# A change to a kernel

A Trainium2 kernel in Tile. Each change is traced through the code before it is run; then its result is given, and at the end why.

## The inputs

From the reference program:

~~~python
D_MODEL = 1024
BATCH = 1
SEQ = 2048
DEPTH = 2
N_MEM = 256
N_MIXERS = 2
N_A = (DEPTH + 1) // 2
N_B = DEPTH // 2
MIX_WIDTH = D_MODEL
MEM_HEADS = 4
MEM_HEAD_DIM = MIX_WIDTH // 4 // MEM_HEADS
MEM_WIDTH = MEM_HEADS * MEM_HEAD_DIM
MIXER_WIDTH = MIX_WIDTH - MEM_WIDTH
GLA_HEADS = 4
GLA_DV = MIXER_WIDTH // GLA_HEADS
GLA_DK = GLA_DV // 2
GLA_HK = GLA_HEADS * GLA_DK
GLA_GATE_RANK = 16
GLA_GATE_TAU = 16.0
GLA_CHUNK = 64
GLA_IN = 2 * GLA_HK + MIXER_WIDTH + GLA_GATE_RANK + MEM_WIDTH + MIX_WIDTH
DIL_GROUPS = ((128, 1), (512, 4), (2048, 16))
DIL_HEADS = 6
DIL_HEAD_DIM = MIXER_WIDTH // DIL_HEADS
DIL_IN = len(DIL_GROUPS) * 3 * MIXER_WIDTH + MEM_WIDTH + MIX_WIDTH
ROPE_THETA = 500000.0
ROPE_DIM = DIL_HEAD_DIM // 4
NORM_EPS = 1e-6
kernel_name = "hybrid_gla_dilated_memxattn"
_drawn_inputs = setup_inputs
def setup_inputs(seed: int = 0) -> dict:
    key = jax.random.key(seed)
    ks = jax.random.split(key, 16)
    f32 = jnp.float32
    nrm = lambda k, shape, scale: jax.random.normal(k, shape, f32) * scale
    return {
        "x": nrm(ks[0], (BATCH, SEQ, D_MODEL), 1.0),
        "mem": nrm(ks[1], (BATCH, N_MEM, D_MODEL), 1.0),
        "mem_norm_w": 1.0 + nrm(ks[2], (D_MODEL,), 0.02),
        "norm_w": 1.0 + nrm(ks[3], (DEPTH, D_MODEL), 0.02),
        "w_memkv": nrm(ks[4], (DEPTH, D_MODEL, 2 * MEM_WIDTH), D_MODEL ** -0.5),
        "w_out": nrm(ks[5], (DEPTH, MIX_WIDTH, D_MODEL), MIX_WIDTH ** -0.5),
        "w_in_a": nrm(ks[6], (N_A, D_MODEL, GLA_IN), D_MODEL ** -0.5),
        "w_gate_up": nrm(ks[7], (N_A, GLA_GATE_RANK, GLA_HK), GLA_GATE_RANK ** -0.5),
        "b_gate": nrm(ks[8], (N_A, GLA_HK), 0.1),
        "gla_norm_w": 1.0 + nrm(ks[9], (N_A, GLA_DV), 0.02),
        "w_in_b": nrm(ks[10], (N_B, D_MODEL, DIL_IN), D_MODEL ** -0.5),
        "final_norm_w": 1.0 + nrm(ks[11], (D_MODEL,), 0.02),
    }
def setup_inputs(seed=0):
    import zlib
    import numpy as np
    out = dict(_drawn_inputs(seed))
    spreads = {}
    factors = {'mem_norm_w': 8.0,
     'norm_w': 3.057,
     'b_gate': 2.872,
     'gla_norm_w': 5.984,
     'final_norm_w': 2.829}
    for name, (base, spread) in spreads.items():
        noise = np.random.default_rng([zlib.crc32(name.encode()), seed]).standard_normal(out[name].shape)
        drawn = base * np.exp(spread * noise) if base else spread * noise
        out[name] = __import__('jax').numpy.asarray(drawn.astype(out[name].dtype))
    for name, factor in factors.items():
        out[name] = (out[name] * factor).astype(out[name].dtype)
    return out
~~~

## The kernel

This version passes the check below. Parts that the changes do not touch are left out, as marked.

~~~python
import math
from contextlib import ExitStack
import concourse.bass as bass
import concourse.tile as tile
from concourse import mybir
F32 = mybir.dt.float32
F32R = mybir.dt.float32r
F16 = mybir.dt.float16
BF16 = mybir.dt.bfloat16
I32 = mybir.dt.int32
AF = mybir.ActivationFunctionType
ALU = mybir.AluOpType
AX = mybir.AxisListType
P = 128
T = 2048
D = 1024
KT = 8
NB = 16
# ... lines 19 to 31 left out
def trunk(ctx, tc, a, out):
    nc = tc.nc
    PE, V, A, G, SY = nc.tensor, nc.vector, nc.scalar, nc.gpsimd, nc.sync
    uid = [0]
    def tl(pool, shape, dt, tag):
        uid[0] += 1
        return pool.tile(shape, dt, name=f"{tag}_{uid[0]}", tag=tag)
    def pool(name, bufs=1, side="left", space=None):
# ... lines 40 to 43 left out
    ps_tr = ctx.enter_context(pool("ps_tr", 2, space=PS))
# ... lines 45 to 50 left out
    stg = ctx.enter_context(pool("stg", 1))
# ... lines 52 to 59 left out
    id16 = tl(cp, [P, P], F16, "id16")
# ... lines 61 to 80 left out
        V.tensor_scalar(out=e, in0=src, scalar1=lo, scalar2=None, op0=ALU.max)
        V.tensor_scalar(out=e.bitcast(I32), in0=e.bitcast(I32), scalar1=0x7F800000,
                        scalar2=None, op0=ALU.bitwise_and)
        V.tensor_scalar(out=dst_inv, in0=e, scalar1=1.0 / target, scalar2=None, op0=ALU.mult)
# ... lines 85 to 89 left out
    def norm_scale(raw, junk, cps, dve_sq=False):
        rm = tl(sp, [P, 2], F32, "rm")
        for i in range(2):
            hv = raw[:, 4 * i:4 * i + 4, :]
            if dve_sq and i == 1:
                V.tensor_tensor_reduce(out=junk[i], in0=hv, in1=hv, scale=1.0, scalar=0.0, op0=ALU.mult,
# ... lines 96 to 99 left out
        V.tensor_tensor(out=rb, in0=rm[:, 0:1], in1=rm[:, 1:2], op=ALU.add)
# ... lines 101 to 103 left out
        A.activation(out=s, in_=tot, func=AF.Ln, bias=tiny)
        A.activation(out=s, in_=s, func=AF.Exp, scale=-0.5, bias=lscale)
        V.tensor_scalar(out=s.bitcast(I32), in0=s.bitcast(I32), scalar1=0x7F800000, scalar2=None,
                        op0=ALU.bitwise_and)
# ... lines 108 to 110 left out
    def load_w(wt, srcs, n, invh, staging, tag, cps, dve_sq=False):
# ... lines 112 to 118 left out
        for i in range(2):
            ks = slice(4 * i, 4 * i + 4)
            A.activation(out=wt[:, 0, ks], in_=raw[:, ks], func=AF.Copy, scale=s)
            V.scalar_tensor_tensor(out=wt[:, 1, ks], in0=raw[:, ks], scalar=s, in1=wt[:, 0, ks],
                                   op0=ALU.mult, op1=ALU.subtract)
# ... lines 124 to 126 left out
    def load_w256(ap, invh, wpool, spool=None, cps=None):
        wt = tl(wpool, [P, 2, KT, 256], F16, "w")
        return wt, load_w(wt, [(0, ap)], 256, invh, spool or stg, "stg", cps or ps_tr)
    def rstd_of(ss, n, dim):
        t = tl(sp, [P, n], F32, f"rs{n}")
        A.activation(out=t, in_=ss, func=AF.Ln, scale=1.0 / dim, bias=eps)
        A.activation(out=t, in_=t, func=AF.Exp, scale=-0.5)
        return t
    def rowss(x, junkp):
        j = tl(junkp, [P, D], BF16, "e")
        ss = tl(sp, [P, 1], F32, "ss")
        A.activation(out=j, in_=x, func=AF.Square, accum_out=ss)
        return ss
    def split_T(src, n, emit):
        for k0 in range(0, n, 4):
            k1 = min(k0 + 4, n)
            t = bank(ps_tr)
            for k in range(k0, k1):
                PE.transpose(t[:, (k - k0) * P:(k - k0 + 1) * P], src[:, k * P:(k + 1) * P], ident)
            emit(k0, k1, t[:, :(k1 - k0) * P])
    def split_P(src, n, hl, pt):
        fl = hl.rearrange("p a n -> p (a n)")
        hi, lo = fl[:, :n], fl[:, n:2 * n]
        A.activation(out=hi, in_=src, func=AF.Copy)
        G.tensor_tensor(out=lo, in0=src, in1=hi, op=ALU.subtract)
# ... lines 152 to 158 left out
    def proj(o, hT, wt, c0, n):
        for k in range(KT):
            mm3(o, hT[:, 0, k, :], hT[:, 1, k, :], wt[:, 0, k, c0:c0 + n], wt[:, 1, k, c0:c0 + n],
                k == 0, k == KT - 1)
    def mem_kv(i, memT, spools):
        wk = tl(spools[0], [P, KT, 256], F32, "stg")
        SY.dma_start(wk, a["w_memkv"][i, :, 0:256].rearrange("(k p) n -> p k n", p=P))
        wv = tl(spools[1], [P, KT, 256], F32, "stg")
        SY.dma_start(wv, a["w_memkv"][i, :, 256:512].rearrange("(k p) n -> p k n", p=P))
        kv = tl(wp, [P, 4, 512], F16, "w")
        invs = []
        for j, w in ((0, wk), (1, wv)):
# ... lines 171 to 182 left out
            invs.append(inv)
            A.activation(out=kv[:, 2 * j, :], in_=t, func=AF.Copy, scale=s)
            V.scalar_tensor_tensor(out=kv[:, 2 * j + 1, :], in0=t, scalar=s, in1=kv[:, 2 * j, :],
                                   op0=ALU.mult, op1=ALU.subtract)
        SY.dma_start(kv_d[i].rearrange("j p n -> p j n"), kv)
        return invs
    def load_mem(i, pl, invs, iq, flip=False):
        kk = tl(pl, [P, 4, 256], F16, f"kk{i}")
        kl = tl(pl, [P, 4, 256], F16, f"kl{i}")
        G.memset(kl if flip else kl[64:128], 0.0)
        vm = tl(pl, [P, 2, 512], F16, f"vm{i}")
# ... lines 194 to 199 left out
        V.tensor_scalar(out=sc, in0=iq, scalar1=invs[0], scalar2=0.125 / SQ, op0=ALU.mult, op1=ALU.mult)
# ... lines 201 to 203 left out
    def split_qm(t, wk):
        q2 = tl(wk, [P, 4, 2, 64], F16, "qm")
        tv = t.rearrange("p (h d) -> p h d", h=4)
        A.activation(out=q2[:, :, 0, :], in_=tv, func=AF.Copy, scale=SQ)
        V.scalar_tensor_tensor(out=q2[:, :, 1, :], in0=tv, scalar=SQ, in1=q2[:, :, 0, :], op0=ALU.mult,
                               op1=ALU.subtract)
        return q2
    def mem_T(q2, wk):
        qmT = tl(wk, [P, 512], F16, "qmT")
        t = tl(ps_tr, [P, 1024], F16, "ps_tr")
# ... lines 214 to 217 left out
    def mem_scores(mem, qmT, wk, tg, hls):
# ... lines 219 to 222 left out
        for hh in range(2):
# ... lines 224 to 233 left out
            for jj in range(2):
                j = hh * 2 + jj
                A.activation(out=p_[:, jj * 256:(jj + 1) * 256], in_=s[:, jj * 256:(jj + 1) * 256],
                             func=AF.Exp, scale=sc, bias=m2[:, jj:jj + 1], accum_out=den[:, j:j + 1])
            hl = tl(hls[hh][0], [P, 2, 512], F16, hls[hh][1]) if isinstance(hls[hh], tuple) else hls[hh]
            ps.append(split_P(p_, 512, hl, p_.bitcast(F16).rearrange("p (a n) -> p a n", n=P)))
        return ps, den
    def mem_pv(mem, sd, om, po):
# ... lines 242 to 252 left out
                    PE.matmul(ov2[:, :, j * 64:(j + 1) * 64], pth[:, ts], vm[:, :, vs], start=m == 0,
                              stop=False)
                    PE.matmul(ov2[:, 0, j * 64:(j + 1) * 64], ptl[:, ts], vm[:, 0, vs], start=False,
                              stop=m == 1)
        V.reciprocal(den, den)
        V.tensor_scalar(out=den, in0=den, scalar1=ov, scalar2=None, op0=ALU.mult)
        A.activation(out=om, in_=o[:, 256:512], func=AF.Copy)
        V.tensor_tensor(out=om, in0=o[:, 0:256], in1=om, op=ALU.add)
        omv = om.rearrange("p (h d) -> p h d", h=4)
        V.tensor_tensor(out=omv, in0=omv, in1=den.unsqueeze(2).to_broadcast([P, 4, 64]), op=ALU.mult)
    def silu(ps, n, inv, neg, dst, wk, etag="e"):
        e = tl(wk, [P, 512], F32, etag)
        for c0 in range(0, n, 512 if len(inv) == 1 else 256):
            j = c0 // 256
            w = min(n, 512) if len(inv) == 1 else 256
            V.tensor_scalar(out=e[:, c0:c0 + w], in0=ps[:, c0:c0 + w], scalar1=neg[j], scalar2=87.0,
                            op0=ALU.mult, op1=ALU.min)
        A.activation(out=e[:, :n], in_=e[:, :n], func=AF.Exp)
        A.activation(out=e[:, :n], in_=e[:, :n], func=AF.Ln, bias=one1)
        A.activation(out=e[:, :n], in_=e[:, :n], func=AF.Exp, scale=-1.0)
        for c0 in range(0, n, 512 if len(inv) == 1 else 256):
            j = c0 // 256
            w = min(n, 512) if len(inv) == 1 else 256
            V.scalar_tensor_tensor(out=dst[:, c0:c0 + w], in0=ps[:, c0:c0 + w], scalar=inv[j],
                                   in1=e[:, c0:c0 + w], op0=ALU.mult, op1=ALU.mult)
    def neg_of(inv):
        t = col()
        V.tensor_scalar(out=t, in0=inv, scalar1=-1.0, scalar2=None, op0=ALU.mult)
        return t
    x, w_in_a, w_in_b = a["x"], a["w_in_a"], a["w_in_b"]
    hT_d = [tl(dram, [P, 2, KT, P], F16, f"hTd{b}") for b in range(NB)]
    og_d = [tl(dram, [P, 768], F32, f"ogd{b}") for b in range(NB)]
    x1_d = tl(dram, [T, D], F32, "x1d")
    o_d = [[tl(dram, [P, T], F32, f"od{h}_{g}") for g in range(3)] for h in range(6)]
    st_d = [tl(dram, [2, 3, T], F32, f"std{h}") for h in range(6)]
    f_d = [tl(dram, [4, 3, 512], F32, f"fd{h}") for h in range(6)]
    kv_d = tl(dram, [2, 4, P, 512], F16, "kvd")
    a21_d = tl(dram, [P, 2, 4, T // 2], F16, "a21d")
    s_d = {n: tl(dram, [P, 8, 2, 4, P], F16, n + "d") for n in ("S1", "S2", "S3", "S4")}
    v_d = {(hp, g, i): tl(dram, [P, 4, 2, 4, P], F16, f"vd{hp}_{g}_{i}") for hp in range(3) for g in range(3)
           for i in range(2)}
    sg_d = {h: tl(dram, [P, T], F32, f"sgd{h}") for h in range(8)}
    qm_d = [tl(dram, [P, 4, 512], F16, f"qmd{c}") for c in range(4)]
    br_d = [tl(dram, [P, 4, KT, P], F32, f"brd{c}") for c in range(4)]
    pa_ctx = ctx.enter_context(ExitStack())
    wp = pa_ctx.enter_context(pool("wpa", 5))
    ca = pa_ctx.enter_context(pool("ca", 1))
    sga = pa_ctx.enter_context(pool("sga", 1))
    cn = pa_ctx.enter_context(pool("cn", 1))
    def norm_w_scaled(i, p_, apply=True):
        nwb = tl(p_, [P, D], F32, f"nwb{i}")
        SY.dma_start(nwb, bcast_row(a["norm_w"][i], D))
        m = tl(sp, [P, 1], F32, "rm")
        V.tensor_reduce(out=m, in_=nwb, axis=AX.X, op=ALU.max, apply_absolute_value=True)
        s = tl(sp, [P, 1], F32, "ws")
        inv = col()
        pow2(s, inv, m, 2.0 ** -20, 2.0 ** 9)
        if not apply:
            s0 = col()
            V.tensor_copy(s0, s)
            return nwb, inv, s0
        V.tensor_scalar(out=nwb, in0=nwb, scalar1=s, scalar2=None, op0=ALU.mult)
        return nwb, inv
    with ExitStack() as c1:
        k1 = c1.enter_context(pool("k1", 2, "right"))
        k2 = c1.enter_context(pool("k2", 1, "right"))
        k0 = c1.enter_context(pool("k0", 1, "right"))
        w1 = c1.enter_context(pool("w1", 1, "right"))
        s1 = c1.enter_context(pool("s1", 1, "right"))
        def load_x(b):
            xt = tl(k1, [P, D], F32, "x")
            SY.dma_start(xt, x[b * P:(b + 1) * P, :])
            return xt
        def lw1(c0, n, spool, tag="stg"):
# ... lines 327 to 332 stand in the diff
            if b > 0 and b + 1 < NB:
                xts[b + 1] = load_x(b + 1)
# ... lines 335 to 340 stand in the diff
                V.scalar_tensor_tensor(out=hT[:, 1, k0:k1_, :].rearrange("p k n -> p (k n)"), in0=t,
                                       scalar=sh0, in1=hi, op0=ALU.mult, op1=ALU.subtract)
            split_T(xt, KT, emit)
            SY.dma_start(hT_d[b], hT)
            return hT
        wv2, iv2 = lw1(1280, 272, s1)
        hs = [ga(0)]
        xts[1] = load_x(1)
        hs.append(ga(1))
        wv0, iv0 = lw1(768, 256, stg)
        wv1, iv1 = lw1(1024, 256, sga)
        wk1, ik1 = lw1(512, 256, wp, "w")
        wqk, iqk = lw1(256, 256, wp, "w")
        wq0, iq0 = lw1(0, 256, wp, "w")
        iqs = col(2)
        for j, i_ in ((0, iq0), (1, iqk)):
            V.tensor_scalar(out=iqs[:, j:j + 1], in0=i_, scalar1=DK ** -0.5, scalar2=None, op0=ALU.mult)
        wraw = tl(k0, [96, 384], F32, "wraw")
        G.memset(wraw, 0.0)
        for r0 in (0, 32, 64):
            SY.dma_start(wraw[r0:r0 + 16, :], a["w_gate_up"])
            if r0 != 32:
                SY.dma_start(wraw[r0 + 16:r0 + 17, :], a["b_gate"])
        gnw = tl(k2, [P, DV], F32, "gnw")
        SY.dma_start(gnw, bcast_row(a["gla_norm_w"][0], DV))
        bmix = col()
        V.tensor_reduce(out=bmix, in_=gnw, axis=AX.X, op=ALU.max, apply_absolute_value=True)
        wgu = tl(k0, [96, 384], F32R, "wgu")
        A.activation(out=wgu, in_=wraw, func=AF.Copy)
        V.tensor_tensor(out=wgu[64:96, :], in0=wraw[64:96, :], in1=wgu[64:96, :].bitcast(F32),
                        op=ALU.subtract)
        gls = []
        for i in range(2):
            t = tl(k0, [P, 96], F32R, f"gl{i}")
            G.memset(t.bitcast(F32), 0.0)
            G.memset(t[:, 16:17].bitcast(F32), 1.0)
            G.memset(t[:, 80:81].bitcast(F32), 1.0)
            gls.append(t)
        tr2 = tl(k0, [P, 2, P], F32, "tr2")
        SY.dma_start(tr2[:, 0], a["tri"])
        SY.dma_start(tr2[:, 1], a["rev"])
        tr3 = tl(k0, [P, 2, P], F32R, "tr3")
        V.tensor_copy(tr3, tr2)
        tri, rev = tr3[:, 0], tr3[:, 1]
        ind = tl(k0, [P, 2], F32, "ind")
        SY.dma_start(ind, a["ind"])
        cmask = tl(k2, [P, P], I32, "cmask")
        SY.dma_start(cmask, a["cmask"])
        ATs = []
        for i in range(2):
            t = tl(k2, [P, 512], F32, f"AT{i}")
            G.memset(t, 0.0)
            ATs.append(t)
        S = tl(k1, [DK, HA, DV], F32, "S")
        G.memset(S, 0.0)
        def pre_a(b, hT):
            v = tl(k1, [P, 768], F32, "v")
            p0 = bank(ps_mm)
            proj(p0[:, :272], hT, wv2, 0, 272)
            gl = gls[b % 2]
            A.activation(out=gl[:, 0:16], in_=p0[:, 256:272], func=AF.Copy, scale=iv2)
            V.scalar_tensor_tensor(out=gl[:, 32:48], in0=p0[:, 256:272], scalar=iv2,
                                   in1=gl[:, 0:16].bitcast(F32), op0=ALU.mult, op1=ALU.subtract)
            V.tensor_copy(gl[:, 64:80], gl[:, 0:16].bitcast(F32))
            A.activation(out=v[:, 512:768], in_=p0[:, :256], func=AF.Copy, scale=iv2)
            t = bank(ps_tr)
            PE.transpose(t[:96, :P], gl.bitcast(F32), ident)
            glT = tl(k2, [96, P], F32R, "glT")
            V.tensor_copy(glT, t[:96, :P])
            z = bank(ps_g)
            PE.matmul(z[:, :384], glT, wgu, start=True, stop=True)
            la = tl(k2, [P, 384], F32, "la")
            A.activation(out=la, in_=z[:, :384], func=AF.Abs)
            A.activation(out=la, in_=la, func=AF.Exp, scale=-1.0)
            A.activation(out=la, in_=la, func=AF.Ln, bias=one1)
            V.scalar_tensor_tensor(out=la, in0=z[:, :384], scalar=0.0, in1=la, op0=ALU.min,
                                   op1=ALU.subtract)
            bb = bank(ps_g)
            lah = tl(k2, [P, 384], F32R, "lah")
            lal = tl(k2, [P, 384], F32R, "lal")
            A.activation(out=lah, in_=la, func=AF.Copy)
            V.tensor_tensor(out=lal, in0=la, in1=lah.bitcast(F32), op=ALU.subtract)
            PE.matmul(bb[:, :384], tri, lah, start=True, stop=False)
            PE.matmul(bb[:, :384], tri, lal, start=False, stop=True)
            eb = tl(k1, [P, 384], F32, "eb")
            enb = tl(k1, [P, 384], F32, "enb")
            elb = tl(k1, [P, 384], F32, "elb")
            A.activation(out=enb, in_=bb[:, :384], func=AF.Exp, scale=-1.0)
# ... lines 429 to 435 left out
            dec = tl(k1, [DK, 8], F32, "dec")
            A.activation(out=dec, in_=br[:DK, 384:392], func=AF.Exp)
            return hT, (v, eb, enb, elb, dec)
        def pre_b(hT, r):
            v = r[0]
            p1 = bank(ps_mm)
            proj(p1[:, 0:256], hT, wv0, 0, 256)
            A.activation(out=v[:, 0:256], in_=p1[:, 0:256], func=AF.Copy, scale=iv0)
            proj(p1[:, 256:512], hT, wv1, 0, 256)
            A.activation(out=v[:, 256:512], in_=p1[:, 256:512], func=AF.Copy, scale=iv1)
        def scaled(dst, ps, inv):
            V.scalar_tensor_tensor(out=dst, in0=ps, scalar=inv, in1=dst, op0=ALU.mult, op1=ALU.mult)
        def pre_c(hT, r):
            v, eb, enb, elb, dec = r
            p2 = bank(ps_mm)
            proj(p2[:, 0:256], hT, wk1, 0, 256)
            scaled(enb[:, 128:384], p2[:, 0:256], ik1)
            scaled(elb[:, 128:384], p2[:, 0:256], ik1)
        def pre_d(hT, r):
            v, eb, enb, elb, dec = r
            p3 = bank(ps_mm)
            proj(p3[:, 256:512], hT, wqk, 0, 256)
            scaled(enb[:, 0:128], p3[:, 384:512], iqk)
            scaled(elb[:, 0:128], p3[:, 384:512], iqk)
            scaled(eb[:, 256:384], p3[:, 256:384], iqs[:, 1:2])
            proj(p3[:, 0:256], hT, wq0, 0, 256)
            scaled(eb[:, 0:256], p3[:, 0:256], iqs[:, 0:1])
        def gla1(b, r):
            v, eb, enb, elb, dec = r
            dv = dec.rearrange("p (h c) -> p h c", c=2)
            d0 = dv[:, :, 0:1].to_broadcast([DK, HA, P])
            def heads(t):
                return t.rearrange("p (h n) -> p h n", h=HA)
            t = bank(ps_tr)
            for h in range(HA):
                PE.transpose(t[:DK, h * P:(h + 1) * P], enb[:, h * DK:(h + 1) * DK], ident)
            kT = tl(k1, [DK, 512], F32, "kT")
            A.activation(out=kT, in_=t[:DK, :], func=AF.Copy)
            t = bank(ps_tr)
            for h in range(HA):
                PE.transpose(t[:DK, h * P:(h + 1) * P], eb[:, h * DK:(h + 1) * DK], ident)
            qT = tl(k1, [DK, 512], F32, "qT")
            A.activation(out=qT, in_=t[:DK, :], func=AF.Copy)
            qs = tl(k1, [DK, 512], F32, "qs")
            V.tensor_tensor(out=heads(qs), in0=heads(t[:DK, :]), in1=d0, op=ALU.mult)
            am = bank(ps_g)
            for h in range(HA):
                hs_ = slice(h * P, (h + 1) * P)
                PE.matmul(am[:, hs_], kT[:, hs_], qT[:, hs_], start=True, stop=True)
            AT = ATs[b % 2]
            V.copy_predicated(heads(AT), cmask.unsqueeze(1).to_broadcast([P, HA, P]), heads(am))
            return AT, qs
        def gla2(b, r, aq, S):
            v, eb, enb, elb, dec = r
            AT, qs = aq
            ob = [bank(ps_o), bank(ps_x)]
            for h in range(HA):
                o = ob[h // 2][:, (h % 2) * DV:(h % 2 + 1) * DV]
                PE.matmul(o, AT[:, h * P:(h + 1) * P], v[:, h * DV:(h + 1) * DV], start=True, stop=False)
                PE.matmul(o, qs[:, h * P:(h + 1) * P], S[:, h, :], start=False, stop=True)
            Sn = tl(k1, [DK, HA, DV], F32, "S")
            for hp in range(2):
                t = bank(ps_g)
                for h in (2 * hp, 2 * hp + 1):
                    PE.matmul(t[:DK, (h % 2) * DV:(h % 2 + 1) * DV], elb[:, h * DK:(h + 1) * DK],
                              v[:, h * DV:(h + 1) * DV], start=True, stop=True)
                for h in (2 * hp, 2 * hp + 1):
                    V.scalar_tensor_tensor(out=Sn[:, h, :], in0=S[:, h, :], scalar=dec[:, 2 * h + 1:2 * h + 2],
                                           in1=t[:DK, (h % 2) * DV:(h % 2 + 1) * DV], op0=ALU.mult, op1=ALU.add)
            ss = tl(sp, [P, 4], F32, "ss4")
            oj = tl(k2, [P, DV], BF16, "oj")
            for h in range(HA):
                A.activation(out=oj, in_=ob[h // 2][:, (h % 2) * DV:(h % 2 + 1) * DV], func=AF.Square,
                             accum_out=ss[:, h:h + 1])
            r4 = rstd_of(ss, 4, DV)
            og = tl(k1, [P, 768], F32, "og")
            for h in range(HA):
                V.scalar_tensor_tensor(out=og[:, h * DV:(h + 1) * DV],
                                       in0=ob[h // 2][:, (h % 2) * DV:(h % 2 + 1) * DV],
                                       scalar=r4[:, h:h + 1], in1=gnw, op0=ALU.mult, op1=ALU.mult)
            SY.dma_start(og_d[b], og)
            return Sn
        pres = {}
        for b in range(2):
            pres[b] = pre_a(b, hs[b])
        for f in (pre_b, pre_c, pre_d):
            for b in range(2):
                f(*pres[b])
        w2 = []
        wo = []
# ... lines 526 to 535 stand in the diff
                pre_c(*pres[b + 2])
            if b + 2 < NB:
                pre_d(*pres[b + 2])
            if b + 1 < NB:
                aqs[b + 1] = gla1(b + 1, pres[b + 1][1])
            if b == 1:
                memT = tl(s1, [P, KT, NMEM], F32, "stg")
                mnw = tl(wp, [P, D], F32, "w")
                SY.dma_start(mnw, bcast_row(a["mem_norm_w"], D))
                mts = tl(sga, [P, 2, D], F32, "stg")
                for m in range(2):
                    mt = mts[:, m, :]
                    SY.dma_start(mt, a["mem"][m * P:(m + 1) * P, :])
                    r = rstd_of(rowss(mt, k2), 1, D)
                    V.scalar_tensor_tensor(out=mt, in0=mt, scalar=r, in1=mnw, op0=ALU.mult, op1=ALU.mult)
                    def emit(k0_, k1_, t, m=m):
                        V.tensor_copy(memT[:, k0_:k1_, m * P:(m + 1) * P], t.rearrange("p (k n) -> p k n", n=P))
                    split_T(mt, KT, emit)
                kvi = [mem_kv(i, memT, (stg, sga)) for i in range(2)]
            if 2 <= b < 7:
                c0 = 1552 if b == 2 else 1808 + (b - 3) * 256
                w2.append(load_w256(w_in_a[:, c0:c0 + 256], invh0, wp, stg if b % 2 else sga))
    ch = ctx.enter_context(ExitStack())
    h2p = ch.enter_context(pool("h2p", 1, "right"))
    h2T = tl(h2p, [P, 2, KT, T], F16, "h2T")
    with ExitStack() as c2:
        wo_p = c2.enter_context(pool("wo", 1, "right"))
        k1 = c2.enter_context(pool("a2k1", 2, "right"))
        k2 = c2.enter_context(pool("a2k2", 1, "right"))
        nw1, invh1 = norm_w_scaled(1, cn)
        wqm, iqm = w2[0]
        gneg = [neg_of(i) for _, i in w2[1:]]
        mem0 = load_mem(0, ca, kvi[0], iqm)
        V.tensor_scalar(out=bmix, in0=bmix, scalar1=14.0, scalar2=None, op0=ALU.mult)
        bv = tl(sp, [P, 1], F32, "rm")
        V.tensor_scalar(out=bv, in0=kvi[0][1], scalar1=2.0 ** 14, scalar2=None, op0=ALU.mult)
        V.tensor_tensor(out=bmix, in0=bv, in1=bmix, op=ALU.max)
        mhs = ((stg, "stg"), (sga, "stg"))
        def a2_q(b):
            hT = tl(k1, [P, 2, KT, P], F16, "hT")
            SY.dma_start(hT, hT_d[b])
# ... lines 577 to 583 stand in the diff
            sg = tl(k1, [P, D], F32, "sg")
            for gh in range(2):
                pg = bank(ps_mm)
                for j in range(2):
                    proj(pg[:, j * 256:(j + 1) * 256], hT, w2[1 + gh * 2 + j][0], 0, 256)
                silu(pg, 512, [w2[1 + gh * 2 + j][1] for j in range(2)],
                     gneg[gh * 2:gh * 2 + 2], sg[:, gh * 512:(gh + 1) * 512], k2)
            gm = tl(sp, [P, 1], F32, "gm")
            V.tensor_reduce(out=gm, in_=sg, axis=AX.X, op=ALU.max, apply_absolute_value=True)
            V.tensor_tensor(out=gm, in0=gm, in1=bmix, op=ALU.mult)
            st = tl(sp, [P, 1], F32, "stok")
            it = tl(sp, [P, 1], F32, "itok")
# ... lines 596 to 608 stand in the diff
                V.tensor_tensor(out=bT[:, 1, k0:k1_, :].rearrange("p k n -> p (k n)"), in0=t, in1=hi,
                                op=ALU.subtract)
            split_T(sg, KT, emit)
            return bT
        def a2_out(b, bT, it):
            cj = tl(sp, [P, 4], F32, "cj")
            V.tensor_scalar(out=cj, in0=iwo, scalar1=it, scalar2=None, op0=ALU.mult)
            xt = tl(k1, [P, D], F32, "x")
            SY.dma_start(xt, x[b * P:(b + 1) * P, :])
            for gh in range(2):
                po = bank((ps_o, ps_x)[gh])
                for j in range(2):
                    jj = gh * 2 + j
                    proj(po[:, j * 256:(j + 1) * 256], bT, wo[jj][0], 0, 256)
                    V.scalar_tensor_tensor(out=xt[:, jj * 256:(jj + 1) * 256], in0=po[:, j * 256:(j + 1) * 256],
                                           scalar=cj[:, jj:jj + 1], in1=xt[:, jj * 256:(jj + 1) * 256],
                                           op0=ALU.mult, op1=ALU.add)
            SY.dma_start(x1_d[b * P:(b + 1) * P, :], xt)
            return xt
        def a2_h2(b, xt):
            r = rstd_of(rowss(xt, k2), 1, D)
            xn = tl(k1, [P, D], F32, "sg")
            V.scalar_tensor_tensor(out=xn, in0=xt, scalar=r, in1=nw1, op0=ALU.mult, op1=ALU.mult)
            if 0 < b < NB - 2:
                hl = as_[:, 2:4].rearrange("p a b n -> p (a b n)")
                A.activation(out=hl[:, 0:D], in_=xn, func=AF.Copy)
                V.tensor_tensor(out=hl[:, D:2 * D], in0=xn, in1=hl[:, 0:D], op=ALU.subtract)
                SY.dma_start_transpose(h2T[:, :, :, b * P:(b + 1) * P].rearrange("p a k n -> p (a k) n"), hl)
                a2_save(b)
                return
            def emit(k0, k1_, t):
                tv = t.rearrange("p (k n) -> p k n", n=P)
                hi = h2T[:, 0, k0:k1_, b * P:(b + 1) * P]
                A.activation(out=hi, in_=tv, func=AF.Copy)
                V.tensor_tensor(out=h2T[:, 1, k0:k1_, b * P:(b + 1) * P], in0=tv, in1=hi, op=ALU.subtract)
            split_T(xn, KT, emit)
            a2_save(b)
        def a2_save(b):
            if b % 8 >= 4:
                x = b // 8 * 4 + b % 4
                for hl in range(2):
                    SY.dma_start(a21_d[:, hl, :, x * P:(x + 1) * P], h2T[:, hl, 0:4, b * P:(b + 1) * P])
        def a2_sums(i):
            b = i // 4 * 8 + i % 4
            (h11, l11), (h12, l12), (h21, l21), (h22, l22) = (
                [h2T[:, hl, 4 * k:4 * k + 4, d * P:(d + 1) * P] for hl in range(2)] for d in (b, b + 4) for k in (0, 1))
            x, s = (ag[:, y].rearrange("p a n -> p (a n)").bitcast(F32).rearrange("p (k n) -> p k n", k=4)
                    for y in (1, 2))
            def split(t, name, o, eng):
                o = o.rearrange("p a (k n) -> p a k n", k=4)
                A.activation(out=o[:, 0], in_=t, func=AF.Copy)
                eng.tensor_tensor(out=o[:, 1], in0=t, in1=o[:, 0], op=ALU.subtract)
                SY.dma_start(s_d[name][:, i], o)
            G.tensor_tensor(out=x, in0=h21, in1=l21, op=ALU.add)
            V.tensor_tensor(out=s, in0=h22, in1=l22, op=ALU.add)
            V.tensor_tensor(out=s, in0=s, in1=x, op=ALU.add)
            os_ = [ag[:, 3]] * 3 if i + 1 == len(SUMS_AT) else [as_[:, 1], ag[:, 3], as_[:, 1]]
            split(s, "S1", os_[0], V)
            G.tensor_tensor(out=x, in0=h11, in1=x, op=ALU.subtract)
            G.tensor_tensor(out=x, in0=x, in1=l11, op=ALU.add)
            split(x, "S3", os_[1], V)
            V.tensor_tensor(out=s, in0=s, in1=h11, op=ALU.subtract)
            V.tensor_tensor(out=s, in0=s, in1=l11, op=ALU.subtract)
            split(s, "S2", os_[2], V)
            V.tensor_tensor(out=s, in0=h12, in1=s, op=ALU.subtract)
            V.tensor_tensor(out=s, in0=s, in1=l12, op=ALU.add)
            split(s, "S4", ag[:, 3], V)
        hT, om = a2_q(0)
        for j in range(4):
            wt = tl(wo_p, [P, 2, KT, 256], F16, f"wo{j}")
            wo.append((wt, load_w(wt, [(0, a["w_out"][0, :, j * 256:(j + 1) * 256])], 256, None,
                                  (stg, sga)[j % 2], "stg", ps_tr)))
        iwo = col(4)
        for j in range(4):
            V.tensor_copy(iwo[:, j:j + 1], wo[j][1])
        as_ = tl(stg, [P, 4, 2, 512], F16, "stg")
        ag = tl(sga, [P, 4, 2, 512], F16, "stg")
        mhs = (as_[:, 0], ag[:, 0])
        gt = a2_gate(hT)
        xt = None
        for b in range(NB):
            bT = a2_branch(b, om, gt[0], gt[1])
            it = gt[2]
            if b + 1 < NB:
                hT, om = a2_q(b + 1)
                gt = a2_gate(hT)
            xo = a2_out(b, bT, it)
            if b > 0:
                a2_h2(b - 1, xt)
                if b in SUMS_AT:
                    a2_sums(SUMS_AT.index(b))
            xt = xo
        a2_h2(NB - 1, xt)
# ... lines 702 to 721 left out
    def pair_raw(c0s, now=True):
        d = dict(raw=tl(stg, [P, KT, 256], F32, "stg"), w=[], m=len(c0s), c0=c0s)
# ... lines 724 to 731 left out
    def pair_sq(d):
        d["w"] = [tl(wp, [P, 2, KT, P], F16, "w") for _ in range(d["m"])]
# ... lines 734 to 737 left out
    def pair_sum(d, cps, common=False):
# ... lines 739 to 747 left out
        A.activation(out=d["sc"], in_=tot, func=AF.Ln, bias=tiny)
        A.activation(out=d["sc"], in_=d["sc"], func=AF.Exp, scale=-0.5, bias=lscale)
    def pair_scale(d):
        n, m, s = d["n"], d["m"], d["sc"]
        V.tensor_scalar(out=s.bitcast(I32), in0=s.bitcast(I32), scalar1=0x7F800000, scalar2=None,
                        op0=ALU.bitwise_and)
        inv = col(n)
        V.reciprocal(inv, s)
        V.tensor_scalar(out=inv, in0=inv, scalar1=invh1, scalar2=None, op0=ALU.mult)
# ... lines 757 to 762 left out
    def pair_hi(d, j):
        A.activation(out=d["w"][j][:, 0], in_=d["raw"][:, :, j * P:(j + 1) * P], func=AF.Copy, scale=d["s"][j])
    def pair_lo(d, j):
        w = d["w"][j]
        V.scalar_tensor_tensor(out=w[:, 1], in0=d["raw"][:, :, j * P:(j + 1) * P], scalar=d["s"][j], in1=w[:, 0],
                               op0=ALU.mult, op1=ALU.subtract)
# ... lines 769 to 784 left out
    with ExitStack() as cv:
# ... lines 786 to 793 left out
        Ss = {n: tl(svp, [P, 8, 2, 4, P], F16, n) for n in ("S1", "S2", "S4")}
        def c2(shape=(512,)):
            return tl(c2p, [P, *shape], F32, "c2")
        def quad(i, k, hl, x, n=1):
            t0 = x // 4 * 1024 + i * 512 + x % 4 * P
            return h2T[:, hl, 4 * k:4 * k + 4, t0:t0 + n * P]
# ... lines 800 to 803 left out
        def split(t, hi, lo, eng):
            A.activation(out=hi, in_=t, func=AF.Copy)
            eng.tensor_tensor(out=lo, in0=t, in1=hi, op=ALU.subtract)
        def sums(x):
# ... lines 808 to 812 left out
            V.tensor_tensor(out=s, in0=s, in1=x11, op=ALU.subtract)
            split(s, Ss["S2"][:, x, 0], Ss["S2"][:, x, 1], V)
            x12 = f32q(0, 1, x, V)
            V.tensor_tensor(out=s, in0=x12, in1=s, op=ALU.subtract)
            split(s, Ss["S4"][:, x, 0], Ss["S4"][:, x, 1], V)
            G.tensor_tensor(out=x21, in0=x11, in1=x21, op=ALU.subtract)
# ... lines 819 to 822 left out
        def load_s3(x):
            for hl in range(2):
                SY.dma_start(quad(1, 0, hl, x), s_d["S3"][:, x, hl])
        COMBOS = ("B11", "T2", "T1", "T3", "B21", "T4", "B22")
        def set_raw(c0):
            raw = tl(stg, [P, KT, 256], F32, "stg")
# ... lines 829 to 833 left out
        def set_norm(d, cps):
            d["t"] = tl(wp, [P, 2, 2, 4, P], F16, "w")
# ... lines 836 to 838 left out
        def set_diff(d, n):
            x, y = {"T1": ("B12", "B11"), "T2": ("B22", "T1"), "T3": ("B22", "B12"), "T4": ("B21", "T2")}[n]
            d["src"][n] = c2((4, P))
            G.tensor_tensor(out=d["src"][n], in0=d["src"][x], in1=d["src"][y], op=ALU.subtract)
        def set_split(d):
            n = COMBOS[d["at"]]
            if d["at"] in (2, 4, 6):
                d["t"] = tl(wp, [P, 2, 2, 4, P], F16, "w")
# ... lines 847 to 849 left out
            A.activation(out=w[:, 0], in_=d["src"][n], func=AF.Copy, scale=d["s"])
            V.scalar_tensor_tensor(out=w[:, 1], in0=d["src"][n], scalar=d["s"], in1=w[:, 0], op0=ALU.mult,
                                   op1=ALU.subtract)
        def sblock(w, cc, sc, side, done):
# ... lines 854 to 868 left out
            A.activation(out=c11, in_=product(0, "A11"), func=AF.Copy, scale=sc)
# ... lines 870 to 873 left out
            A.activation(out=c22, in_=product(2, "S1"), func=AF.Copy, scale=sc)
# ... lines 875 to 890 left out
        def out_v(u, h, c, t):
            g = u[1]
            vh = tl(vv_, [P, 2, 512], F16, "vh")
            hi, lo = fold(vh[:, 0], g), fold(vh[:, 1], g)
            A.activation(out=hi, in_=perm(t, g), func=AF.Copy)
            (G if h else V).tensor_tensor(out=lo, in0=perm(t, g), in1=hi, op=ALU.subtract)
            vo = tl(vv_, [P, 8, P], F16, "vo")
# ... lines 898 to 906 left out
        def out_gate(h, c, t):
# ... lines 908 to 911 left out
            A.activation(out=e, in_=e, func=AF.Exp, scale=-1.0)
            V.tensor_tensor(out=t, in0=t, in1=e, op=ALU.mult)
            SY.dma_start(sg_d[h][:, c * 512:(c + 1) * 512], t)
        def out_q(c, pr, t):
            qv = tl(c2p, [P, 2, 512], F16, "c2")
            A.activation(out=qv[0:64, 0], in_=t[0:64], func=AF.Copy, scale=SQ)
            A.activation(out=qv[64:128, 1], in_=t[64:128], func=AF.Copy, scale=SQ)
            V.scalar_tensor_tensor(out=qv[64:128, 0], in0=t[0:64], scalar=SQ, in1=qv[0:64, 0],
                                   op0=ALU.mult, op1=ALU.subtract)
            V.scalar_tensor_tensor(out=qv[0:64, 1], in0=t[64:128], scalar=SQ, in1=qv[64:128, 1],
                                   op0=ALU.mult, op1=ALU.subtract)
            SY.dma_start(qm_d[c][:, 2 * pr:2 * pr + 2], qv)
        onats, qms, sds, msg = {}, {}, {}, {}
        def mem_q(p_):
            if p_ < NB:
                qms[p_] = tl(qk_, [P, 512], F16, "qmT")
# ... lines 928 to 931 left out
        def mem_b(p_):
            if p_ % 4 == 0:
                onats[p_ // 4] = [tl(mk, [P, 2, 256], F32, f"om{x}") for x in range(2)]
# ... lines 935 to 939 left out
        def mem_out(c):
            for pr in range(2):
                sg = msg[c][pr]
# ... lines 943 to 946 left out
                V.tensor_tensor(out=sg, in0=t2, in1=sg, op=ALU.mult)
                SY.dma_start(br_d[c][:, :, 6 + pr, :], sg.rearrange("p (n t) -> p n t", n=4))
# ... lines 949 to 951 left out
        def gate4(c):
            t = proj_t(wg4["w"][0], c)
            e, sg = c2(), c2()
# ... lines 955 to 957 left out
            A.activation(out=e, in_=e, func=AF.Exp, scale=-1.0)
            V.scalar_tensor_tensor(out=sg, in0=t, scalar=wg4["inv"][0], in1=e, op0=ALU.mult, op1=ALU.mult)
            SY.dma_start(sg_d[4][:, c * 512:(c + 1) * 512], sg)
# ... lines 961 to 999 left out
        after = None
        for n, (kind, key, c0) in enumerate(sets):
# ... lines 1002 to 1005 left out
            for cc in range(2):
                p_ = n * 2 + cc - 1
                def side(i):
# ... lines 1009 to 1026 left out
                    if i == 4:
                        if 0 <= p_ - 1 < NB:
# ... lines 1029 to 1031 left out
                    if i == 5 and 0 <= p_ < NB:
                        mem_a(p_)
                        mem_q(p_ + 1)
                    if i == 1 and 1 < p_ < NB + 2 and p_ % 4 == 1:
# ... lines 1036 to 1043 left out
                if end:
                    for hl in range(2):
                        SY.dma_start(h2T[:, hl, 0:4, H * cc + 512:H * cc + 1024],
                                     a21_d[:, hl, :, cc * 512:(cc + 1) * 512])
# ... lines 1048 to 1064 left out
    def load_v(n, x):
        u, i = heads[n]
        if x == 0:
            hds[n]["v"] = tl(vp, [P, 4, 2, 4, P], F16, "v")
        SY.dma_start(hds[n]["v"][:, x], v_d[u[0], u[1], i][:, x])
    def evac(t, j, c, g, dst, X):
        r0 = 64 * (c // 2) + 32 * j
        A.activation(out=X[r0:r0 + 32, :], in_=t[0:32, :], func=AF.Copy)
        hi = gdst(dst[:, 0, :], g, c)
        A.activation(out=hi, in_=perm(t, g), func=AF.Copy, scale=SQ)
        V.scalar_tensor_tensor(out=gdst(dst[:, 1, :], g, c), in0=perm(t, g), scalar=SQ, in1=hi, op0=ALU.mult,
                               op1=ALU.subtract)
# ... lines 1077 to 1081 left out
        V.tensor_tensor(out=X, in0=X, in1=rope[0][:, cs], op=ALU.mult)
        return W
    def rope_b(g, X, W):
        V.tensor_tensor(out=W, in0=X, in1=W, op=ALU.add)
        A.activation(out=fold(X.bitcast(F16)[:, 0:512], g), in_=perm(W, g), func=AF.Copy, scale=SQ)
    def rope_c(c, g, dsts, X, W):
        hl = X.bitcast(F16).rearrange("p (a n) -> p a n", a=2)
        hi, lo = fold(hl[:, 0], g), fold(hl[:, 1], g)
        V.scalar_tensor_tensor(out=lo, in0=perm(W, g), scalar=SQ, in1=hi, op0=ALU.mult, op1=ALU.subtract)
        for y in range(2):
            for j in range(2):
                r0 = 64 * y + 32 * j
                for x in range(2):
                    V.tensor_copy(gdst(dsts[j][0:32, x, :], g, c + 2 * y), fold(hl[r0:r0 + 32, x], g))
    def att_scores(hd, step, mid=None):
# ... lines 1097 to 1110 left out
        at = 0
        slots = []
        for jj, j in enumerate(js):
            w = 2 if j % nb > 0 else 1
            ws.append(w)
# ... lines 1116 to 1121 left out
        at = 0
        for jj, w in enumerate(ws):
            V.tensor_tensor_reduce(out=pm[:, at:at + w * P], in0=s[:, at:at + w * P],
                                   in1=masks["mw" if w == 2 else "mf"], scale=1.0,
                                   scalar=NEG, op0=ALU.add, op1=ALU.max, accum_out=mx[:, jj:jj + 1])
            at += w * P
        V.tensor_scalar(out=st[:, jc:jc + 2], in0=mx, scalar1=nsc, scalar2=LSP, op0=ALU.mult, op1=ALU.add)
        if mid:
            mid()
        at = 0
        for jj, j in enumerate(js):
            p_ = pm[:, at:at + ws[jj] * P]
            at += ws[jj] * P
            A.activation(out=p_, in_=p_, func=AF.Exp, scale=sc, bias=st[:, jc + jj:jc + jj + 1],
                         accum_out=st[:, ns + jc + jj:ns + jc + jj + 1])
        pth, ptl = split_P(pm[:, :at], at, tl(pk, [P, 2, 512], F16, "ph"), tl(pk, [P, 8, P], F16, "pt"))
        runs = []
        for jj, hf, sl in slots:
# ... lines 1140 to 1142 left out
            else:
                runs.append([kb, sl, 1, js[jj] % 4])
# ... lines 1145 to 1175 left out
    def stats_out(hd, x, t, stT):
# ... lines 1177 to 1181 left out
        for s_ in range(2):
            rows = stT[s_ * ns:(s_ + 1) * ns, :].rearrange("p (r l) -> p r l", r=n)
            dv = st_d[h][s_, g, :].rearrange("(r f b l) -> f b r l", r=n, f=nph, b=nb)
            if g == 0:
                SY.dma_start(dv[0][x * ns:(x + 1) * ns], rows)
            elif g == 1:
                for p_ in range(nph):
                    SY.dma_start(dv[p_], rows[p_ * 4:(p_ + 1) * 4])
# ... lines 1190 to 1199 left out
    def prep_mix(d):
        h, c, n, nm, dn = d
        mn = tl(gk, [16, P], F32, "mn")[:, 0:n]
        V.tensor_tensor(out=mn, in0=nm[:, 0, :], in1=nm[:, 1, :], op=ALU.min)
        V.tensor_tensor(out=mn, in0=mn, in1=nm[:, 2, :], op=ALU.min)
        for g in range(3):
            V.tensor_tensor(out=nm[:, g, :], in0=mn, in1=nm[:, g, :], op=ALU.subtract)
        A.activation(out=nm, in_=nm, func=AF.Exp)
        return h, c, n, nm, dn, mn
    def prep_out(h, c, n, nm, dn, mn):
        V.tensor_tensor(out=dn, in0=dn, in1=nm, op=ALU.mult)
        V.tensor_tensor(out=mn, in0=dn[:, 0, :], in1=dn[:, 1, :], op=ALU.add)
        V.tensor_tensor(out=mn, in0=mn, in1=dn[:, 2, :], op=ALU.add)
# ... lines 1213 to 1222 left out
    def item_og(h, c, osb=None):
        cs = slice(c * 512, (c + 1) * 512)
        sg = tl(bk, [P, 512], F32, "sg")
        SY.dma_start(sg, sg_d[h][:, cs])
        og = tl(gk, [P, 3, 512], F32, "og")
        if h < 5:
            SY.dma_start(og[:, 0, :], o_d[h][0][:, cs])
        SY.dma_start(og[:, 1, :].rearrange("p (f l) -> p f l", f=4), gdst(o_d[h][1], 1, c))
        SY.dma_start(og[:, 2, :].rearrange("p (f l) -> p f l", f=16), gdst(o_d[h][2], 2, c))
        return h, c, sg, og
# ... lines 1233 to 1238 left out
    def item_mul(it, fb, osb=None):
        h, c, sg, og = it
        o0 = og[:, 0, :] if osb is None else osb
        G.tensor_tensor(out=fb[:, 2], in0=og[:, 2, :].rearrange("p (q l) -> p q l", q=16),
                        in1=fb[:, 2], op=ALU.mult)
        V.tensor_tensor(out=fb[:, 0], in0=o0.rearrange("p (l q) -> p q l", q=16),
                        in1=fb[:, 0], op=ALU.mult)
        f1v = fb[:, 1].rearrange("p (r f) l -> p r f l", f=4)
        G.tensor_tensor(out=f1v, in0=og[:, 1, :].rearrange("p (f l r) -> p r f l", f=4, r=4),
                        in1=f1v, op=ALU.mult)
    def item_sum(it, fb, osb=None):
        h, c, sg, og = it
        acc = fb[:, 0]
        f1v = fb[:, 1].rearrange("p (r f) l -> p r f l", f=4)
        V.tensor_tensor(out=acc, in0=acc, in1=fb[:, 2], op=ALU.add)
        V.tensor_tensor(out=acc, in0=acc, in1=fb[:, 1], op=ALU.add)
        sv = sg.rearrange("p (l q) -> p q l", q=16)
        V.tensor_tensor(out=sv, in0=acc, in1=sv, op=ALU.mult)
        if osb is None:
            SY.dma_start(br_d[c][:, :, h, :], sg.rearrange("p (n t) -> p n t", n=4))
        return sg
    NH = len(heads)
    NS = 8 * NH
    hds, live = {}, {}
    wcur, wnext = cur, nxt
    def gate_e(t):
        e = tl(bk, [P, 512], F32, "rx")
        V.tensor_scalar(out=e, in0=t, scalar1=gneg5, scalar2=87.0, op0=ALU.mult, op1=ALU.min)
        A.activation(out=e, in_=e, func=AF.Exp)
        A.activation(out=e, in_=e, func=AF.Ln, bias=one1)
        A.activation(out=e, in_=e, func=AF.Exp, scale=-1.0)
        return e
    def gate_out(t, c, e):
        sg = tl(bk, [P, 512], F32, "sg2")
        V.scalar_tensor_tensor(out=sg, in0=t, scalar=wg5["inv"][0], in1=e, op0=ALU.mult, op1=ALU.mult)
        SY.dma_start(sg_d[5][:, c * 512:(c + 1) * 512], sg)
    def scores(at, mid=None):
# ... lines 1276 to 1279 left out
    def later(s, f, *a_):
        todo.setdefault(s, []).append(lambda: f(*a_))
# ... lines 1282 to 1310 left out
    with ExitStack() as c5:
        c5.enter_context(tc.manual_schedule(engines={getattr(mybir.EngineType, e_) for e_ in MANUAL}))
        chunk = None
        for s in range(NS):
# ... lines 1315 to 1333 left out
            if e == 0:
# ... lines 1335 to 1338 left out
                hds[n] = dict(u=u, h=u[0] * 2 + i, sc=sc, nsc=neg_of(sc), pv={}, st={}, osb={},
                              ns=16 if n + 1 < NH else 4, qk=[tl(qp, [P, 2, T], F16, nm) for nm in ("q", "k")])
# ... lines 1341 to 1367 left out
            if s == NS - 1:
                raws = {0: wo_raw(0, tl(stg, [P, KT, 256], F32, "stg"))}
# ... lines 1370 to 1375 left out
    def wo_hi(raw, hi, lo):
        A.activation(out=hi, in_=raw, func=AF.Copy)
    def wo_lo(raw, hi, lo):
        V.tensor_tensor(out=lo, in0=raw, in1=hi.bitcast(F32), op=ALU.subtract)
# ... lines 1380 to 1395 left out
    def load_br(p_):
        for k0, k1 in ((0, 5), (6, 8)):
            o = 0 if k0 == 0 else 5
            SY.dma_start(brs[p_ % 2][:, o:o + k1 - k0], br_d[p_ // 4][:, p_ % 4, k0:k1])
# ... lines 1400 to 1411 left out
    def w_split(x, j, kh):
        ks = slice(4 * kh, 4 * kh + 4)
        if j == 0:
            hl = wo0[kh], wo0[2 + kh]
        elif j == 1:
            hl = [w[:, ks] for w in wo1]
        else:
            hl = [w[:, ks, (j - 2) * 256:(j - 1) * 256] for w in wo2]
        split_later(x, raws[j][:, ks], *hl)
# ... lines 1421 to 1431 left out
    def last_sum(c, x):
        sg = item_sum(*its.pop(c))
        b5s[c] = b5[:, c % 2]
        split_later(x, sg, b5s[c][:, 0], b5s[c][:, 1])
    x1v = x1_d.rearrange("(b p) d -> b p d", p=P)
    ov = out.rearrange("(b p) d -> b p d", p=P)
    def load_x(p_):
        fs.setdefault(p_, dict(p=p_, t={})).update(x=xts[p_ % 4], ss=tl(sp, [P, 4], F32, "ss4"), n=0, e=tl(pk, [P, D], BF16, "pm"))
# ... lines 1440 to 1443 left out
    def b_lo(p_):
        wo_lo(brs[p_ % 2], *bhs[p_ % 4])
        if p_ + 2 < NB:
# ... lines 1447 to 1471 left out
        V.tensor_tensor(out=d["x"][:, cs], in0=t[:, :hi_ - lo_], in1=d["x"][:, cs], op=ALU.add)
        A.activation(out=d["e"][:, cs], in_=d["x"][:, cs], func=AF.Square,
                     accum_out=d["ss"][:, d["n"]:d["n"] + 1])
        d["n"] += 1
    def f_end(d, w=D):
        tot = tl(sp, [P, 1], F32, "ss")
        V.tensor_reduce(out=tot, in_=d["ss"][:, :d["n"]], axis=AX.X, op=ALU.add)
        r = rstd_of(tot, 1, D)
        xt = d["x"]
        for c0 in range(0, D, w):
            cs = slice(c0, c0 + w)
            V.scalar_tensor_tensor(out=xt[:, cs], in0=xt[:, cs], scalar=r, in1=fw[:, cs], op0=ALU.mult,
                                   op1=ALU.mult)
            SY.dma_start(ov[d["p"]][:, cs], xt[:, cs])
    for x in range(14):
# ... lines 1487 to 1510 left out
        if x == 2:
            raws[1] = wo_raw(1, tl(stg, [P, KT, 256], F32, "stg"))
# ... lines 1513 to 1515 left out
        if x == 5:
            hv = tl(vp, [P, 2, D], F32R, "v")
            bhs += [[kp(hv[:, y]) for y in range(2)], [kp(tl(wp, [P, D], F32R, "w"))]]
        if x == 6:
            raws[2] = wo_raw(2, tl(stg, [P, KT, 256], F32, "stg"))
# ... lines 1521 to 1527 left out
        if x == 8:
# ... lines 1529 to 1532 left out
            bhs[1].append(bh[0])
            bhs += [bh[1:3], bh[3:5]]
            raws[3] = wo_raw(3, tl(f0, [P, KT, 256], F32, "raw"))
            fw = tl(f0, [P, D], F32, "fw")
            SY.dma_start(fw, bcast_row(a["final_norm_w"], D))
# ... lines 1538 to 1548 left out
        if x == 10:
            b5 = tl(stg, [P, 2, 2, 512], F32R, "stg")
            xts += [t[:, y] for nm in ("q", "k") for t in (tl(qp, [P, 2, D], F32, nm),) for y in range(2)]
# ... lines 1552 to 1563 left out
    for p_ in range(NB):
# ... lines 1565 to 1568 left out
        if 3 <= p_ < NB - 1:
# ... lines 1570 to 1573 left out
        if 3 <= p_ < NB - 1:
# ... lines 1575 to 1577 left out
        if p_ + 1 < NB:
# ... lines 1579 to 1586 left out
        if 2 < p_ + 2 < NB:
# ... lines 1588 to 1622 left out
_INS = {
    "x": (T, D), "mem": (NMEM, D), "mem_norm_w": (D,), "norm_w": (2, D), "w_memkv": (2, D, 512),
    "w_out": (2, D, D), "w_in_a": (D, 2832), "w_gate_up": (16, 384), "b_gate": (1, 384),
    "gla_norm_w": (1, DV), "w_in_b": (D, 8192), "final_norm_w": (D,),
}
def kernel(**inputs):
# ... lines 1629 to 1638 left out
    out = nc.dram_tensor("out_0", (T, D), F32, kind="ExternalOutput").ap()
# ... lines 1640 to 1642 left out
    return r.results[0]["out_0"].reshape(1, T, D)
~~~

## The check

Each version is built for the chip and then run in the instruction-level simulator with its race detector on. The run must end, and the outputs must be finite and agree with the reference within bounds. A version can fail by a data race, a semaphore race, a deadlock, NaN or inf, wrong values, a read of memory that it has not written, or a refusal by the build. The simulator fills memory that was never written with NaN and refuses most reads of bytes that still belong to an earlier tile. Tile gives a tile its slot at its first write; tiles of one tag take their slots in the order in which the code first writes them, while other ready work may be reordered; a deadlock over slots is found when the kernel is built.

## Change 1, to the kernel above

~~~diff
--- before.py
+++ after.py
@@ -327,6 +327,7 @@
             wt = tl(w1, [P, 2, KT, n], F16, f"w1_{c0}")
             return wt, load_w(wt, [(0, w_in_a[:, c0:c0 + n])], n, invh0, spool, tag, ps_x, c0 != 1280)
         xts = {0: load_x(0)}
+        rows = []
         nw0, invh0, sh0 = norm_w_scaled(0, k0, False)
         def ga(b):
             xt = xts.pop(b)
@@ -335,6 +336,16 @@
             r = rstd_of(rowss(xt, k2), 1, D)
             V.scalar_tensor_tensor(out=xt, in0=xt, scalar=r, in1=nw0, op0=ALU.mult, op1=ALU.mult)
             hT = tl(k1, [P, 2, KT, P], F16, "hT")
+            if b >= 5:
+                if b == 5:
+                    rows.append(tl(s1, [P, 2, 2, D], F16, "stg"))
+                hl = rows[0][:, b % 2]
+                A.activation(out=hl[:, 0], in_=xt, func=AF.Copy, scale=sh0)
+                V.scalar_tensor_tensor(out=hl[:, 1], in0=xt, scalar=sh0, in1=hl[:, 0], op0=ALU.mult,
+                                       op1=ALU.subtract)
+                SY.dma_start_transpose(hT.rearrange("p a k n -> p (a k) n"), hl.rearrange("p a n -> p (a n)"))
+                SY.dma_start(hT_d[b], hT)
+                return hT
             def emit(k0, k1_, t):
                 hi = hT[:, 0, k0:k1_, :].rearrange("p k n -> p (k n)")
                 A.activation(out=hi, in_=t, func=AF.Copy, scale=sh0)
@@ -526,10 +537,12 @@
         aqs = {0: gla1(0, pres[0][1])}
         for b in range(NB):
             S = gla2(b, pres[b][1], aqs[b], S)
-            if b + 2 < NB:
+            if b < 2:
                 hT = ga(b + 2)
             if b + 2 < NB:
                 pres[b + 2] = pre_a(b + 2, hT)
+            if 0 < b and b + 3 < NB:
+                hT = ga(b + 3)
             if b + 2 < NB:
                 pre_b(*pres[b + 2])
             if b + 2 < NB:
@@ -577,7 +590,7 @@
             pq = bank(ps_mm)
             proj(pq[:, :256], hT, wqm, 0, 256)
             qm = split_qm(pq[:, :256], k2)
-            om = tl(k1, [P, 256], F32, "om")
+            om = tl(k2, [P, 256], F32, "om")
             mem_pv(mem0, mem_scores(mem0, mem_T(qm, k2), k2, ("mp", "mpt"), mhs), om, ps_g)
             return hT, om
         def a2_gate(hT):
@@ -596,13 +609,19 @@
             pow2(st, it, gm, 2.0 ** -40, 2.0 ** 14)
             return sg, st, it
         def a2_branch(b, om, sg, st):
-            og = tl(k2, [P, 768], F32, "og")
+            hl = tl(k2, [P, 2 * D], F16, "og")
+            og = hl.bitcast(F32)[:, 0:768]
             SY.dma_start(og, og_d[b])
             V.scalar_tensor_tensor(out=sg[:, 0:768], in0=og, scalar=st, in1=sg[:, 0:768], op0=ALU.mult,
                                    op1=ALU.mult)
             V.scalar_tensor_tensor(out=sg[:, 768:1024], in0=om, scalar=st, in1=sg[:, 768:1024], op0=ALU.mult,
                                    op1=ALU.mult)
             bT = tl(k2, [P, 2, KT, P], F16, "bT")
+            if b + 1 < NB:
+                A.activation(out=hl[:, 0:D], in_=sg, func=AF.Copy)
+                V.tensor_tensor(out=hl[:, D:2 * D], in0=sg, in1=hl[:, 0:D], op=ALU.subtract)
+                SY.dma_start_transpose(bT.rearrange("p a k n -> p (a k) n"), hl)
+                return bT
             def emit(k0, k1_, t):
                 hi = bT[:, 0, k0:k1_, :].rearrange("p k n -> p (k n)")
                 A.activation(out=hi, in_=t, func=AF.Copy)
~~~

### Trace

1. The diff, hunk by hunk.
   - Hunk 1 adds `rows = []`, a Python list.
   - Hunk 2 gives `ga(b)` a branch for `b >= 5`. A tile `[P, 2, 2, D]` F16 from `s1`, tag "stg", is made once at b == 5. Halves `b % 2` are filled by `A.activation` and `V.scalar_tensor_tensor`, then an SY transposing DMA fills `hT`, and `hT` is stored to `hT_d[b]`.
   - Hunk 3 calls `ga(b + 2)` only for b < 2 and adds `ga(b + 3)` between `pre_a` and `pre_b` for b > 0.
   - Hunk 4 moves `om` from `k1` (2 slots) to `k2` (1 slot).
   - Hunk 5 turns `og` into a float32 view of an F16 tile `hl` `[P, 2 * D]`, tag "og", and for b + 1 < NB fills `bT` by a transposing DMA instead of PE.

2. Does the new loop make every block once, and does each `pre_a` get the right `hT`? Before the loop `hs` holds blocks 0 and 1.
   - Trip 0: `ga(2)`, `pre_a(2, hT2)`; `0 < b` is false.
   - Trip 1: `ga(3)`, `pre_a(3, hT3)`, then `ga(4)` rebinds `hT`.
   - Trip 2: no first call; `pre_a(4, hT4)`, then `ga(5)`.
   - Trip 7: `pre_a(9, hT9)`, `ga(10)`.
   - Trip 12: `pre_a(14, hT14)`, `ga(15)`.
   - Trip 13: `pre_a(15, hT15)`, and 16 < NB is false.

   The later stages use `pres[b + 2]`, which holds its own `hT` through `return hT, (v, eb, enb, elb, dec)`, so the rebinding does not reach them.

3. Tag "hT" in `k1` has two slots. Does the early `ga(b + 3)` need a third? In trip 1, hT3 takes the slot of hT1, whose last readers, `pre_d(1)` and the store, precede the loop. hT4 needs the slot of hT2, whose last compute reader is `pre_d(2)` in trip 0. In trip 2, hT5 needs the slot of hT3, done by `pre_d(3)` in trip 1. In general `ga(b + 3)` waits for `pre_d(b + 1)`, one trip earlier in the code. Only blocks b + 2 and b + 3 are live, so there is no cycle.

4. Tag "x" in `k1` also has two slots. `ga(4)` pops x4 and loads x5 over x3. The readers of x3 all lie in `ga(3)`, which comes earlier in the same trip. From b = 6 on, the reader of the previous x is the A and V split in the earlier `ga`, again before the load. The pop always finds its key: `xts[b + 1] = load_x(b + 1)` runs in every `ga` with b from 1 to 14. The "e", "ss" and "rs1" tiles live only inside one call.

5. Pool `s1` has one slot for "stg", with three users: the staging of `lw1(1280, 272, s1)`, `memT`, and now `rows[0]`. What is their order? The staging is consumed before `hs = [ga(0)]`. `memT` is made at the end of trip 1 under `if b == 1:`, and its readers, both `mem_kv` calls, stand in that same block. `rows[0]` is made inside `ga(5)`, called in trip 2, so its first write follows all code on `memT`.

   Could `memT` wait on anything issued after `ga(5)`? The `mem_kv` calls use `stg`, `sga` and `wp`. The earlier `lw1(512, 256, wp, "w")` and its two neighbours use `wp` only as the staging argument `spool`; their weights sit in `w1`. Thus no long-lived weight pins a `wp` slot, and the later `load_w256` calls follow. No later code in `c1` asks for `s1`, so holding `rows[0]` until `ga(15)` blocks nobody.

   Size: the staging needs 8 * 272 * 4 = 8704 bytes, `rows[0]` needs 2 * 2 * 1024 * 2 = 8192. The slot does not grow.

6. Are the halves of `rows[0]` reused safely? Block 7 writes half 1 again after block 5's transposing DMA read it. Both are accesses to one live tile, so the write-after-read is recorded between A or V and the DMA. Both subhalves are fully written before the DMA reads 2 * 1024 elements per partition. No unwritten bytes are read.

7. Is the transposed content the same? The DMA takes `hl` as [128 tokens, 2048] and writes `[P, 16, 128]`. Column (a * 8 + k) * 128 + p of token n becomes `hT[p, a, k, n]`, which is what the PE path gave. `a2_h2` uses this same form with `"p a k n -> p (a k) n"`.

   The scale now acts with tokens on partitions instead of features. Is `sh0` equal on all partitions? `norm_w_scaled` reduces `nwb`, loaded by `bcast_row`, so each partition sees the same row and the same maximum, hence one value everywhere. High part and remainder are the same arithmetic done before the transpose instead of after. The 16-bit transpose moves those values intact.

8. Is the transposing DMA legal? The Trainium skill's DMA page requires an HWDGE issuer, an SBUF destination, a 2-byte dtype, a partition count in 16s and 32-byte alignment. SY issues, dtype is F16, 128 partitions; the halves start at multiples of 4096 bytes within the tile.

   The same page warns that two transposing streams in flight from different queues corrupt each other. Every printed transposing DMA here comes from SY, one stream, including those in `a2_h2`. The following `SY.dma_start(hT_d[b], hT)` reads what the transpose wrote, and being on one queue does not order it by itself. Tile records that dependence on the tile `hT` and waits for the completion semaphore. The `proj` matmuls get the same wait.

9. `om` with one slot: `a2_q(0)` writes om0 in `mem_pv`, `a2_branch(0)` reads it, then `a2_q(1)` writes om1. The loop runs `bT = a2_branch(b, om, ...)` before `hT, om = a2_q(b + 1)`, so om(b) has had its last reader before om(b + 1) is first written. The last value, om15, is read in trip 15. One slot suffices, with less overlap. A cycle would need `a2_branch(b)` to wait on `a2_q(b + 1)`, and its inputs `sg`, `st` and `og_d[b]` all come earlier.

10. The view `og` covers bytes 0 to 3071 of the 4096-byte `hl`. `SY.dma_start(og, og_d[b])` is its first write, and V reads it once. Next `A.activation(out=hl[:, 0:D], in_=sg)` overwrites bytes 0 to 2047. Could A overtake V's read of `og`? A reads all of `sg`, including columns 768 to 1023 written by V's second instruction. So it waits for that one and also for V's first instruction, the one that reads `og`; the access to the shared tile is recorded as well. V's remainder writes bytes 2048 to 4095, overlapping the old `og` tail, but needs A's output first. By then the read has finished.

    The DMA reads 2048 elements, all rewritten as F16. At b = 15 only `og` is used and the old PE path runs.

11. `bT` has one slot in `k2`. bT(b + 1) is first written by the transpose in `a2_branch(b + 1)`, after `a2_out(b)` has consumed bT(b). That SY wait targets matmuls earlier in code, which need the `wo` weights loaded before the loop. `sg` in its two "sg" slots keeps its last readers inside `a2_branch`, so xn(b - 1) still takes the slot of sg(b) after that branch. The F16 range is unchanged, since the same scaled `sg` was cast before.

12. Space in the second stage: `k1` loses 2 * 1024 bytes for `om`, `k2` gains 1024 for `om` and 4096 - 3072 = 1024 for "og". The net is zero.

13. Operands: `hl.bitcast(F32)` widens 2048 F16 to 1024 F32; the kernel already takes such a view in `a2_sums`. The tile `hl` is given whole to the transposing DMA where `a2_h2` gives a view; plain `dma_start` calls take whole tiles, and the printed lines show no bar. A and V operands are SBUF, at partition 0.

14. No fault was found. The riskiest access is the first write of `rows[0]` into the slot of `memT`; `ga(5)` in trip 2 following `kvi = [mem_kv(i, memT, (stg, sga)) ...]` in trip 1 closes it. Next is the overlay of `og` and `hl`, closed by A's read of the finished `sg`. The forecast is that the version passes.

Verdict before the run: it passes the check (chance of passing: 88 in 100).

### Result

The version passed the check.

## Why change 1 passed

A near version deadlocked:

~~~text
DeadlockException: Deadlock detected!
Tile stg_325_1537 (needed by I-1538, InstDMACopy from kernel.py::165) is waiting for a slot of tag 'stg' of pool 'stg' (bufs=1); all of that tag's slots are held by stg_312_1473.
Tile stg_313_1475 (needed by I-1476, InstDMACopy from kernel.py::167) is waiting for a slot of tag 'stg' of pool 'sga' (bufs=1); all of that tag's slots are held by stg_301_1432.
Tile stg_299_1429 (needed by I-1446, InstTensorCopy from kernel.py::565) is waiting for a slot of tag 'stg' of pool 's1' (bufs=1); all of that tag's slots are held by stg_289_1271.
[cut]
~~~

From that version to this one:

~~~diff
--- before.py
+++ after.py
@@ -337,6 +337,6 @@
             V.scalar_tensor_tensor(out=xt, in0=xt, scalar=r, in1=nw0, op0=ALU.mult, op1=ALU.mult)
             hT = tl(k1, [P, 2, KT, P], F16, "hT")
-            if b >= 4:
-                if b == 4:
+            if b >= 5:
+                if b == 5:
                     rows.append(tl(s1, [P, 2, 2, D], F16, "stg"))
                 hl = rows[0][:, b % 2]
~~~

The riskiest place is the single slot of tag "stg" in `s1`, shared by `memT` and `rows[0]`. The rule comes from the check's text: a slot is given at first write, in code order. `rows[0]` is held from its first `ga` until `ga(15)` in trip 12.

With `if b >= 5:` the tile is made in `ga(5)`, called in trip 2. That is after `memT` and both `mem_kv` calls, which stand at the end of trip 1 under `if b == 1:`.

The near version made it at `b == 4`. `ga(4)` is called in trip 1 by `hT = ga(b + 3)`, ahead of `memT`. Its message fits: stg_299_1429, needed by an InstTensorCopy (memT's `V.tensor_copy` in `emit`), waits in `s1` for stg_289_1271, which by position is `rows[0]`. The two other waits are its `mem_kv` stagings: one on stg_301_1432, likely `mts`, the other on the previous `mem_kv` staging.

The report is cut before the closing link. Likely, the transposes of `mts` fill the two `ps_tr` banks, and the copy into `memT` cannot empty them. `pre_a` then gets no bank, `hT` slots are not freed, and `ga(15)` never releases `rows[0]`.

The trace in hindsight. Step 5 decided it: `rows[0]` is first written in trip 2, after all code on `memT`, and step 14 rightly named this the riskiest access. 

At least two steps rest on something unprinted. Step 5's 8704 bytes assume the staging shape inside `load_w`, whose lines are left out. Step 11's "xn(b - 1) still takes the slot of sg(b)" guesses a slot choice; from b = 2 the order sg(2), xn(0), sg(3), xn(1) may equally give xn(1) the slot of xn(0). Nothing depends on it.

The pass settles for the simulator the doubts over the transposed layout, the `og` overlay and the single `om` slot. What the chip does is not run.

To carry over. When a long-lived tile joins a one-slot tag, find the loop trip of its first write and check that every shorter-lived tile of that tag is written and read earlier in the code, or first written only after the long-lived tile's last use; moving a call one block ahead can reverse that order.
